# A change to a kernel

A Trainium2 kernel in Tile. Each change is traced through the code before it is run; then its result is given, and at the end why.

## The inputs

From the reference program:

~~~python
D_MODEL = 1024
BATCH = 1
SEQ = 2048
DEPTH = 1
DEC_BATCH = 1
DEC_SEQ = 32
PAST_LEN = 512
CHUNK = 64
D_MIX = D_MODEL
D_POOL = D_MIX // 2
D_HG = D_MIX - D_POOL
POOL_WINDOWS = (2, 4, 8, 16)
N_POOL_GROUPS = len(POOL_WINDOWS)
POOL_GROUP = D_POOL // N_POOL_GROUPS
POOL_HIST = max(POOL_WINDOWS) - 1
HG_HEAD_DIM = 128
HG_HEADS = D_HG // HG_HEAD_DIM
D_IN = D_POOL + 4 * D_HG
D_FF = -(-8 * D_MODEL // (3 * 256)) * 256
EPS = 1e-6
kernel_name = "hymba_pool_hgrn2_stream_step"
_drawn_inputs = setup_inputs
def setup_inputs(seed: int = 0) -> dict:
    key = jax.random.key(seed)
    ks = jax.random.split(key, 20)
    f32 = jnp.float32
    def nrm(k, shape, scale):
        return jax.random.normal(k, shape, f32) * scale
    return {
        "x_prompt": nrm(ks[0], (BATCH, SEQ, D_MODEL), 1.0),
        "x_sample": nrm(ks[1], (DEC_BATCH, DEC_SEQ, D_MODEL), 1.0),
        "cache_pool": nrm(ks[2], (DEPTH, DEC_BATCH, POOL_HIST, D_POOL), 1.0),
        "state_hgrn": nrm(ks[3], (DEPTH, DEC_BATCH, HG_HEADS, HG_HEAD_DIM, HG_HEAD_DIM), 0.5),
        "g_pre_mix": 1.0 + nrm(ks[4], (DEPTH, D_MODEL), 0.05),
        "w_in": nrm(ks[5], (DEPTH, D_MODEL, D_IN), D_MODEL ** -0.5),
        "w_pool": nrm(ks[6], (DEPTH, N_POOL_GROUPS, POOL_GROUP, POOL_GROUP), POOL_GROUP ** -0.5),
        "pool_scale": 1.0 + nrm(ks[7], (DEPTH, D_POOL), 0.05),
        "lb_logits": nrm(ks[8], (DEPTH + 1, D_HG), 0.5),
        "g_hg_norm": 1.0 + nrm(ks[9], (DEPTH, HG_HEAD_DIM), 0.05),
        "w_out": nrm(ks[10], (DEPTH, D_MIX, D_MODEL), D_MIX ** -0.5),
        "g_post_mix": 1.0 + nrm(ks[11], (DEPTH, D_MODEL), 0.05),
        "g_pre_ffn": 1.0 + nrm(ks[12], (DEPTH, D_MODEL), 0.05),
        "w_gate": nrm(ks[13], (DEPTH, D_MODEL, D_FF), D_MODEL ** -0.5),
        "w_up": nrm(ks[14], (DEPTH, D_MODEL, D_FF), D_MODEL ** -0.5),
        "w_down": nrm(ks[15], (DEPTH, D_FF, D_MODEL), D_FF ** -0.5),
        "g_post_ffn": 1.0 + nrm(ks[16], (DEPTH, D_MODEL), 0.05),
    }
def setup_inputs(seed=0):
    import zlib
    import numpy as np
    out = dict(_drawn_inputs(seed))
    spreads = {}
    factors = {}
    for name, (base, spread) in spreads.items():
        noise = np.random.default_rng([zlib.crc32(name.encode()), seed]).standard_normal(out[name].shape)
        drawn = base * np.exp(spread * noise) if base else spread * noise
        out[name] = __import__('jax').numpy.asarray(drawn.astype(out[name].dtype))
    for name, factor in factors.items():
        out[name] = (out[name] * factor).astype(out[name].dtype)
    return out
~~~

## The kernel

This version passes the check below. Parts that the changes do not touch are left out, as marked.

~~~python
from contextlib import ExitStack
import numpy as np
import concourse.bass as bass
import concourse.tile as tile
from concourse import mybir
F32 = mybir.dt.float32
F32R = mybir.dt.float32r
BF16 = mybir.dt.bfloat16
I32 = mybir.dt.int32
AF = mybir.ActivationFunctionType
ALU = mybir.AluOpType
PSUM = bass.MemoryType.PSUM
P = 128
D = 1024
KD = D // P
NH = 4
DFF = 2816
NJ = DFF // P
SEQ = 2048
HALF = 1024
NS = 32
HIST = 15
WINDOWS = (2, 4, 8, 16)
EPS = 1e-6
NWHL = 5
NSB = 4
LOOK = 1
TMAX = HALF + NS
CHUNK = 128
NCH = HALF // CHUNK
C_ID = 0
C_MASK = P
NGRP = 6
C_RC = C_MASK + NGRP * 64
C_END = C_RC + 4 * 16
def shape_constants():
# ... lines 37 to 44 left out
    for lev in (1, 2, 3, 4):
        h = 1 << lev
        tr = t[(t // h) % 2 == 1]
        m.append((s[:, None] // (2 * h) == tr[None, :] // (2 * h)) & ((s[:, None] // h) % 2 == 0))
    for i, mm in enumerate(m):
        c[:, C_MASK + 64 * i:C_MASK + 64 * (i + 1)] = np.tile(mm.astype(np.float32), (1, 4))
    for g, w in enumerate(WINDOWS):
        c[:, C_RC + 16 * g:C_RC + 16 * (g + 1)] = 1.0 / np.minimum(np.arange(16) + 1, w).astype(np.float32)[None, :]
    return c
def MANUAL(nc):
    return {mybir.EngineType.PE}
def body(tc, ins, outs, cst):
    nc = tc.nc
    ctx = ExitStack()
    with ctx:
        CP = ctx.enter_context(tc.tile_pool(name="cp", bufs=1))
        XP = ctx.enter_context(tc.tile_pool(name="xp", bufs=16))
        ZP = ctx.enter_context(tc.tile_pool(name="zp", bufs=20))
        WP = ctx.enter_context(tc.tile_pool(name="wp", bufs=3))
        SP = ctx.enter_context(tc.tile_pool(name="sp", bufs=2))
        MM = ctx.enter_context(tc.tile_pool(name="mm", bufs=4, space=PSUM))
        AX = ctx.enter_context(tc.tile_pool(name="ax", bufs=4, space=PSUM))
        DP = ctx.enter_context(tc.tile_pool(name="dp", bufs=1, space=bass.MemoryType.DRAM))
        def ztile(name, shape=None, dt=F32):
            return ZP.tile(shape or [P, TMAX], dt, tag="z", name=name)
        def xtile(name):
            return XP.tile([P, TMAX], F32R, tag="x", name=name)
        def mmbank(name="mmb"):
            return MM.tile([P, 512], F32, tag="mm", name=name)
        def axbank(name="axb"):
            return AX.tile([P, 512], F32, tag="ax", name=name)
        def small(name, shape, bufs=4, dt=F32):
            return SP.tile(shape, dt, tag=name, name=name, bufs=bufs)
        def t2(name, shape=None):
            return SP.tile(shape or [P, 512], F32, tag="t2", name=name, bufs=5)
        cons = CP.tile([P, C_END], F32, name="cons")
        nc.sync.dma_start(out=cons, in_=cst)
        ident = cons[:, C_ID:C_ID + P]
        x_p = ins["x_prompt"][0]
        x_s = ins["x_sample"][0]
        w_in = ins["w_in"][0]
        w_out = ins["w_out"][0]
        w_gate = ins["w_gate"][0]
        w_up = ins["w_up"][0]
# ... lines 89 to 91 left out
        vec = CP.tile([P, 32], F32, name="vec")
        for ap, r0, n in ((ins["g_pre_mix"], 0, 8), (ins["g_pre_ffn"], 8, 8), (ins["pool_scale"], 16, 4),
                          (ins["lb_logits"], 20, 8), (ins["g_hg_norm"], 28, 1)):
# ... lines 95 to 99 left out
        lbt = CP.tile([P, 5, 4], F32, name="lbt")
        la, lz = vec[:, 20:24], vec[:, 24:28]
        nc.vector.tensor_tensor(lbt[:, 0], la, lz, ALU.max)
        nc.vector.tensor_tensor(lbt[:, 1], la, lbt[:, 0], ALU.subtract)
        nc.vector.tensor_tensor(lbt[:, 2], lz, lbt[:, 0], ALU.subtract)
        nc.scalar.activation(lbt[:, 1:3], lbt[:, 1:3], AF.Exp)
        nc.vector.tensor_tensor(lbt[:, 2], lbt[:, 1], lbt[:, 2], ALU.add)
        nc.vector.reciprocal(lbt[:, 2], lbt[:, 2])
        nc.vector.tensor_tensor(lbt[:, 3], lbt[:, 1], lbt[:, 2], ALU.mult)
        nc.vector.tensor_scalar(lbt[:, 4], lbt[:, 3], -1.0, 1.0, ALU.mult, ALU.add)
        lb, oml = lbt[:, 3], lbt[:, 4]
        gpm = CP.tile([P, D], F32, name="gpm")
        gpf = CP.tile([P, D], F32, name="gpf")
        nhalf = CP.tile([P, 4], F32, name="nhalf")
        nc.gpsimd.memset(nhalf, -0.5)
        wpool = CP.tile([P, 4, P], F32, name="wpool")
        hist = CP.tile([P, 4, 16], F32, name="hist")
        shist = CP.tile([P, 4, 16], F32, name="shist")
        attn = [CP.tile([P, 4, P], F32, name=f"attn{i}") for i in range(2)]
        cmp_ = [CP.tile([P, 4, 32], F32, name=f"cmp{i}") for i in range(2)]
        cmps = CP.tile([32, 1, 32], F32, name="cmps")
        for tl in attn + cmp_ + [cmps]:
            nc.gpsimd.memset(tl, 0.0)
        nc.vector.memset(hist, 0.0)
        state = [CP.tile([P, P], F32, name=f"state{h}") for h in range(NH)]
        x1d = DP.tile([SEQ + NS, D], F32, name="x1d")
        def late_constants():
            nc.sync.dma_start(out=gpm, in_=ins["g_post_mix"][0:1, :].broadcast_to([P, D]))
            nc.sync.dma_start(out=gpf, in_=ins["g_post_ffn"][0:1, :].broadcast_to([P, D]))
            nc.sync.dma_start(out=wpool, in_=ins["w_pool"][0].rearrange("g c d -> c g d"))
            cachet = ztile("cachet", [HIST, 512])
            nc.sync.dma_start(out=cachet, in_=ins["cache_pool"][0, 0])
            cps = axbank("cps")
            for g in range(4):
                nc.tensor.transpose(cps[:, 16 * g:16 * g + HIST], cachet[:, g * P:(g + 1) * P], ident[0:HIST, 0:HIST])
            nc.vector.tensor_copy(shist[:, :, 0:HIST], cps[:, 0:64].rearrange("p (g t) -> p g t", g=4)[:, :, 0:HIST])
        class Pace:
            t = 0.0
            tasks = []
        def tick(ns):
            Pace.t += ns
        def mm(out, l, r, start, stop, ns):
            nc.tensor.matmul(out, l, r, start=start, stop=stop)
            Pace.t += ns
        def rcost(n):
            return max(107.0, n / 2.4 + 2.5)
        class Task:
            def __init__(self, gen, delay=0.0, after=None):
                self.gen, self.ready, self.after, self.done = gen, Pace.t + delay, after, False
                Pace.tasks.append(self)
            def step(self):
                try:
                    self.ready = Pace.t + next(self.gen)
                except StopIteration:
                    self.done = True
                    Pace.tasks.remove(self)
            def finish(self):
                if self.after is not None and not self.after.done:
                    self.after.finish()
                while not self.done:
                    self.step()
        def poll():
            for tk in list(Pace.tasks):
                if tk.done or (tk.after is not None and not tk.after.done):
                    continue
                if tk.ready <= Pace.t:
                    tk.step()
        def split(raw, zslot=False):
            pool, tag, kw = (ZP, "z", {}) if zslot else (WP, "whl", {"bufs": NWHL})
            hi = pool.tile([P, KD * P], F32R, tag=tag, name="whi", **kw)
            lo = pool.tile([P, KD * P], F32R, tag=tag, name="wlo", **kw)
            nc.scalar.copy(hi, raw)
            nc.gpsimd.tensor_tensor(lo, raw, hi.bitcast(F32), ALU.subtract)
            return raw, hi, lo
        def load_cols(w, c0, zslot=False):
            raw = WP.tile([P, KD * P], F32, tag="wraw", name="wraw")
            nc.sync.dma_start(out=raw.rearrange("p (k c) -> p k c", c=P), in_=w[:, c0:c0 + P].rearrange("(k p) c -> p k c", p=P))
            return split(raw, zslot)
        def load_rows2(w, k, c0):
            raw = WP.tile([P, 2 * 512], F32, tag="wraw", name="wrow")
            nc.sync.dma_start(out=raw.rearrange("p (k c) -> p k c", c=512),
                              in_=w[k * P:(k + 2) * P, c0:c0 + 512].rearrange("(k p) c -> p k c", p=P))
            return split(raw)
        def load_down(j, rawz):
            raw = ztile("wdr", [P, D]) if rawz else WP.tile([P, D], F32, tag="wraw", name="wdr")
            nc.sync.dma_start(out=raw, in_=w_down[j * P:(j + 1) * P, :])
            return split(raw, True)
        class Stream:
            items = []
            got = []
            used = 0
        def want(fn):
            Stream.items.append(fn)
        def ahead(n):
            while len(Stream.got) < min(n, len(Stream.items)):
                Stream.got.append(Stream.items[len(Stream.got)]())
        def take():
            i = Stream.used
            Stream.used += 1
            ahead(i + 1 + LOOK)
            r = Stream.got[i]
            Stream.got[i] = None
            return r
        def gemm_cols(w, act, n0, n1, ps):
            _, hi, lo = w
            n = n1 - n0
            cnt = 3 * len(act)
            i = 0
            for k, (ah, al) in enumerate(act):
                wh, wl = hi[:, k * P:(k + 1) * P], lo[:, k * P:(k + 1) * P]
                for a, b in ((wh, ah), (wh, al), (wl, ah)):
                    mm(ps[:, 0:n], a, b[:, n0:n1], i == 0, i == cnt - 1, rcost(n))
                    i += 1
                poll()
        def rms_stats(src, r):
            st = small("st", [P, 3], bufs=8)
            junk = SP.tile([P, D], BF16, tag="junk", name="junk", bufs=1)
            nc.scalar.activation(junk[0:r], src, AF.Square, accum_out=st[0:r, 0:1])
            nc.gpsimd.tensor_scalar(st[0:r, 1:2], st[0:r, 0:1], 1.0 / D, EPS, ALU.mult, ALU.add)
            nc.gpsimd.tensor_tensor(st[0:r, 2:3], st[0:r, 1:2], nhalf[0:r, 0:1], ALU.pow)
            return st[0:r, 2:3]
        def to_channels(tiles, dst, gcol, col0):
            for k in range(KD):
                ps = axbank("tps")
                for i, xn in enumerate(tiles):
                    nc.tensor.transpose(ps[:, i * P:(i + 1) * P], xn[:, k * P:(k + 1) * P], ident)
                    tick(107)
                n = P * len(tiles)
                hi, lo = dst[k]
                nc.scalar.activation(hi[:, col0:col0 + n], ps[:, 0:n], AF.Copy, scale=gcol[:, k:k + 1])
                nc.vector.scalar_tensor_tensor(lo[:, col0:col0 + n], ps[:, 0:n], gcol[:, k:k + 1],
                                               hi[:, col0:col0 + n].bitcast(F32), ALU.mult, ALU.subtract)
                yield 700.0
        def sample_to_channels(xn, dst, gcol, raw):
            ps = axbank("stps")
            for k in range(KD):
                nc.tensor.transpose(ps[:, k * NS:(k + 1) * NS], xn[0:NS, k * P:(k + 1) * P], ident[0:NS, 0:NS])
                tick(60)
            nc.vector.tensor_tensor(raw, ps[:, 0:KD * NS].rearrange("p (k t) -> p k t", t=NS),
                                    gcol.unsqueeze(2).broadcast_to([P, KD, NS]), ALU.mult)
            for k in range(KD):
                hi, lo = dst[k]
                nc.scalar.copy(hi[:, HALF:TMAX], raw[:, k])
                nc.vector.tensor_tensor(lo[:, HALF:TMAX], raw[:, k], hi[:, HALF:TMAX].bitcast(F32), ALU.subtract)
        def sample_sum(dst, ps, nq):
            nc.vector.tensor_copy(dst, ps[0:32, :])
            for q in range(1, nq):
                nc.vector.tensor_tensor(dst, ps[32 * q:32 * q + 32, :], dst, ALU.add)
        def sample_mm(ps, i, n, l, r):
            q = i % 4
            mm(ps[32 * q:32 * q + 32, :], l, r, i < 4, i >= n - 4, 215.0)
        COL_Q, COL_F, COL_I, COL_G = 512, 1024, 1536, 2048
        KORDER = [4, 5, 6, 7, 2, 3, 0, 1]
        class Half:
            pass
        def make_half(B):
            S = Half()
            S.B = B
            S.T = TMAX if B else HALF
            S.tok0 = HALF if B else 0
            S.blocks = [(0, 352), (352, 704), (704, 1056)] if B else [(0, 512), (512, 1024)]
            S.lead = [(0, 256), (256, 512), (512, 784), (784, 1056)] if B else S.blocks
            if B:
                S.groups = [[0]] + [[j, j + 1] for j in range(1, 19, 2)] + [[19, 20, 21]]
            else:
                S.groups = [[j, j + 1, j + 2] for j in range(0, 18, 3)] + [[18, 19], [20, 21]]
            return S
        def front_norm(S, tg):
            if S.hT is None:
                S.hT = [(xtile(f"hThi{k}"), xtile(f"hTlo{k}")) for k in range(KD)]
                if S.B:
                    S.hsr = SP.tile([P, KD, NS], F32, tag="hs", name="hsr", bufs=1)
                    S.ysr = SP.tile([P, KD, NS], F32, tag="ysr", name="ysr", bufs=1)
            xs = []
            for i in range(4):
                xt = ztile("xt", [P, D])
                r0 = S.tok0 + (tg * 4 + i) * P
                nc.sync.dma_start(out=xt, in_=x_p[r0:r0 + P, :])
                r = rms_stats(xt, P)
                nc.vector.tensor_scalar(xt, xt, r, None, ALU.mult)
                xs.append(xt)
            xq = None
            if S.B and tg == 1:
                xq = ztile("xts", [NS, D])
                nc.sync.dma_start(out=xq, in_=x_s)
                r = rms_stats(xq, NS)
                nc.vector.tensor_scalar(xq, xq, r, None, ALU.mult)
            yield 7000.0
            yield from to_channels(xs, S.hT, g_pre, tg * 512)
            if xq is not None:
                sample_to_channels(xq, S.hT, g_pre, S.hsr)
        def front_loads(S):
            for tg in range(2):
                for k in range(0, KD, 2):
                    want(lambda k=k: load_rows2(w_in, k, COL_I))
            for h in range(NH):
                for c in (COL_F, COL_Q, COL_G):
                    want(lambda c=c, h=h: load_cols(w_in, c + h * P))
            for g in (3, 2, 1, 0):
                want(lambda g=g: load_cols(w_in, g * P))
            for tg in range(2):
                for dh in range(2):
                    for ki in range(0, KD, 2):
                        want(lambda ki=ki, dh=dh: load_rows2(w_out, KORDER[ki], dh * 512))
            for j in S.groups[0] + S.groups[1]:
                pass
        def values(S, tg):
            va, vb = ztile("va", [P, 2, 512]), ztile("vb", [P, 2, 512])
            S.vt += [va[:, 0], va[:, 1], vb[:, 0], vb[:, 1]]
            smp = S.B and tg == 1
            pss = [mmbank("vps") for _ in range(4)]
            sps = axbank("vsps") if smp else None
            for k in range(0, KD, 2):
                raw, hi, lo = take()
                for kk in range(2):
                    ah, al = S.hT[k + kk]
                    cs = slice(kk * 512, kk * 512 + 512)
                    for i in range(4):
                        ts = slice((tg * 4 + i) * P, (tg * 4 + i + 1) * P)
                        for n, (a, b) in enumerate(((ah, hi), (ah, lo), (al, hi))):
                            mm(pss[i], a[:, ts], b[:, cs], k + kk == 0 and n == 0, k + kk == KD - 1 and n == 2, rcost(512))
                        poll()
                    if smp:
                        sample_mm(sps, k + kk, KD, S.hsr[:, k + kk, :], raw[:, cs])
            for i in range(4):
                if i % 2:
                    nc.vector.tensor_copy(S.vt[tg * 4 + i], pss[i])
                else:
                    nc.scalar.copy(S.vt[tg * 4 + i], pss[i])
            if smp:
                S.vs = small("vs", [NS, 512], bufs=1)
                sample_sum(S.vs, sps, 4)
        def head_products(S, h):
            H = Half()
# ... lines 334 to 362 left out
            S.hgrn = task
        def put_y(S, k, cols, raw):
            hi, lo = S.y[k]
            nc.scalar.copy(hi[:, cols], raw)
            nc.vector.tensor_tensor(lo[:, cols], raw, hi[:, cols].bitcast(F32), ALU.subtract)
        def hgrn(S, H, h):
            B, T = S.B, S.T
# ... lines 370 to 375 left out
            if B:
                blks.append((NCH, 0, gb[1][0:32, 384:480]))
            def group(goff, src, pick):
                for c, j, out in blks:
                    c0 = c * P + 32 * j
                    mm(out[:, goff:goff + 16], k_t[:, c0:c0 + 32], pick(src[:, c0:c0 + 32]), True, True, 34.0)
            def half_of(L):
                return lambda ap: ap.rearrange("p (a two l) -> p a two l", two=2, l=L)[:, :, 1, :]
            toff = 0
            def merge(m, tcur):
                nonlocal toff
                L = 1 << m
# ... lines 388 to 398 left out
            def masked(dst, bank, col0, nch, r):
                bv = bank[0:r, col0:col0 + 96 * nch].rearrange("p (c x) -> p c x", x=96)
                for i in range(NGRP):
# ... lines 402 to 406 left out
                    else:
                        L = 1 << (i - 1)
# ... lines 409 to 412 left out
            STEP = 2600.0
# ... lines 414 to 457 left out
            def out_stage(ops, nch, r):
                st = small("ost", [P, 3, 4], bufs=4)
                junk = SP.tile([P, D], BF16, tag="junk", name="junk", bufs=1)
                for c in range(nch):
                    nc.scalar.activation(junk[0:r, 0:P], ops[0:r, c * P:(c + 1) * P], AF.Square, accum_out=st[0:r, 0, c:c + 1])
                nc.gpsimd.tensor_scalar(st[0:r, 1, 0:nch], st[0:r, 0, 0:nch], 1.0 / P, EPS, ALU.mult, ALU.add)
                nc.gpsimd.tensor_tensor(st[0:r, 2, 0:nch], st[0:r, 1, 0:nch], nhalf[0:r, 0:nch], ALU.pow)
                on = t2("on", [P, 4, P])
                nc.vector.tensor_tensor(on[0:r, 0:nch], ops[0:r, 0:nch * P].rearrange("p (c v) -> p c v", v=P),
                                        st[0:r, 2, 0:nch].unsqueeze(2).broadcast_to([r, nch, P]), ALU.mult)
                return on
            def back(on, nch, r):
                yps = axbank("yps")
                for c in range(nch):
                    nc.tensor.transpose(yps[:, c * r:(c + 1) * r], on[0:r, c, :], ident[0:r, 0:r])
                    tick(107)
                return yps
# ... lines 475 to 540 left out
        def vs_of(S):
            return S.vs
        def pool_products(S, g):
            e_t = ztile("e_t")
            es = small("es", [P, 48], bufs=2) if S.B else None
            nc.vector.tensor_copy(e_t[:, 0:HIST], hist[:, g, 0:HIST])
            w = take()
            for n0, n1 in S.blocks:
                ps = mmbank()
                gemm_cols(w, S.hT, n0, n1, ps)
                m = min(n1, HALF) - n0
                nc.scalar.copy(e_t[:, HIST + n0:HIST + n0 + m], ps[:, 0:m])
                if n1 > HALF:
                    nc.vector.tensor_copy(es[:, HIST:HIST + NS], ps[:, m:m + NS])
            S.pool = Task(pool_mix(S, g, e_t, es), 8500.0, after=S.pool)
            pool_window(S, g, e_t, es)
        def pool_window(S, g, e_t, es):
            w = WINDOWS[g]
            def window(src, L, bufs, d, first):
                cur, lev = src, 1
                n = HIST + L
# ... lines 562 to 581 left out
        def pool_mix(S, g, e_t, es):
# ... lines 583 to 592 left out
            if S.B:
# ... lines 594 to 596 left out
                for src, off, out in ((e_t, HALF, outs[2]), (es, NS, outs[4])):
# ... lines 598 to 600 left out
                    npl = SP.tile([HIST, P], F32, tag="kds", name="npl", bufs=2)
                    nc.vector.tensor_copy(npl, ps[0:HIST, 0:P])
                    nc.sync.dma_start(out=out[0, 0, :, g * P:(g + 1) * P], in_=npl)
            return
            yield
        def project(S, tg):
            smp = S.B and tg == 1
            yms = [ztile("ym", [P, D]) for _ in range(4)]
            yss = ztile("yms", [NS, D]) if smp else None
            for dh in range(2):
                ds = slice(dh * 512, dh * 512 + 512)
                pss = [mmbank("ops") for _ in range(4)]
                sps = axbank("osps") if smp else None
                for ki in range(0, KD, 2):
                    k = KORDER[ki]
                    raw, hi, lo = take()
                    for kk in range(2):
                        ah, al = S.y[k + kk]
                        cs = slice(kk * 512, kk * 512 + 512)
                        for i in range(4):
                            ts = slice((tg * 4 + i) * P, (tg * 4 + i + 1) * P)
                            for n, (a, b) in enumerate(((ah, hi), (ah, lo), (al, hi))):
                                mm(pss[i], a[:, ts], b[:, cs], ki + kk == 0 and n == 0, ki + kk == KD - 1 and n == 2, rcost(512))
                            poll()
                        if smp:
                            sample_mm(sps, ki + kk, KD, S.ysr[:, k + kk, :], raw[:, cs])
                for i in range(4):
                    if i % 2:
                        nc.vector.tensor_copy(yms[i][:, ds], pss[i])
                    else:
                        nc.scalar.copy(yms[i][:, ds], pss[i])
                if smp:
                    sample_sum(yss[:, ds], sps, 4)
            S.post.append(Task(post(S, tg, yms, yss), 0.0, after=S.post[-1] if S.post else None))
        def post(S, tg, yms, yss):
            if S.h2T is None:
                S.h2T = [(xtile(f"h2hi{k}"), xtile(f"h2lo{k}")) for k in range(KD)]
                if S.B:
                    S.hs2 = SP.tile([P, KD, NS], F32, tag="hs", name="hs2", bufs=1)
            def one(ym, xsrc, r, row0):
                xh = [t2("xr") for _ in range(2)]
                for i in range(2):
                    nc.sync.dma_start(out=xh[i][0:r], in_=xsrc[:, i * 512:(i + 1) * 512])
                rs = rms_stats(ym, r)
                nc.vector.scalar_tensor_tensor(ym, ym, rs, gpm[0:r], ALU.mult, ALU.mult)
                for i in range(2):
                    nc.gpsimd.tensor_tensor(ym[:, i * 512:(i + 1) * 512], ym[:, i * 512:(i + 1) * 512], xh[i][0:r], ALU.add)
                nc.sync.dma_start(out=x1d[row0:row0 + r, :], in_=ym)
                rs = rms_stats(ym, r)
                nc.vector.tensor_scalar(ym, ym, rs, None, ALU.mult)
            for i in range(4):
                r0 = S.tok0 + (tg * 4 + i) * P
                one(yms[i], x_p[r0:r0 + P, :], P, r0)
            if yss is not None:
                one(yss, x_s, NS, SEQ)
            yield 15000.0 if yss is None else 17000.0
            yield from to_channels(yms, S.h2T, g_ffn, tg * 512)
            if yss is not None:
                sample_to_channels(yss, S.h2T, g_ffn, S.hs2)
        def ffn_loads(S):
            nlead = 2
            for j in range(NJ):
                for w in (w_gate, w_up):
                    want(lambda w=w, j=j: load_cols(w, j * P, zslot=(j == 1)))
        def gate_up(S, hid, hsm, j, wg, wu, n0, n1):
            n = n1 - n0
            psg = mmbank("psg")
            gemm_cols(wg, S.h2T, n0, n1, psg)
            psu = mmbank("psu")
            gemm_cols(wu, S.h2T, n0, n1, psu)
            sg = t2("sg")
            nc.scalar.activation(sg[:, 0:n], psg[:, 0:n], AF.Silu)
            hr = t2("hr")
            nc.vector.tensor_tensor(hr[:, 0:n], psu[:, 0:n], sg[:, 0:n], ALU.mult)
            hi, lo = hid[j]
            nc.scalar.copy(hi[:, n0:n1], hr[:, 0:n])
            nc.vector.tensor_tensor(lo[:, n0:n1], hr[:, 0:n], hi[:, n0:n1].bitcast(F32), ALU.subtract)
            if n1 > HALF:
                hsm[j] = small("hsm", [P, NS], bufs=4)
                nc.vector.tensor_copy(hsm[j], hr[:, HALF - n0:n])
        def finish(f, r, row0, out):
            xh = [t2("x1r") for _ in range(2)]
            for i in range(2):
                nc.sync.dma_start(out=xh[i][0:r], in_=x1d[row0:row0 + r, i * 512:(i + 1) * 512])
            rs = rms_stats(f[0:r], r)
            for i in range(2):
                ds = slice(i * 512, i * 512 + 512)
                nc.vector.scalar_tensor_tensor(f[0:r, ds], f[0:r, ds], rs, gpf[0:r, ds], ALU.mult, ALU.mult)
                eng = nc.gpsimd if i == 0 else nc.vector
                eng.tensor_tensor(f[0:r, ds], f[0:r, ds], xh[i][0:r], ALU.add)
                nc.sync.dma_start(out=out[:, ds], in_=f[0:r, ds])
        def ffn(S, on_last):
            B = S.B
# ... lines 694 to 696 left out
            for gi, grp in enumerate(S.groups):
                hid, hsm, wd = {}, {}, {}
                last = gi == len(S.groups) - 1
                if gi == 0 and not B:
                    for j in (0, 1):
                        hid[j] = (ztile("hhi", dt=F32R), ztile("hlo", dt=F32R))
                    ws = {}
                    S.post[0].finish()
                    for j in (0, 1):
                        ws[j] = (take(), take())
                        gate_up(S, hid, hsm, j, *ws[j], *S.lead[0])
                    S.post[1].finish()
                    for j in (0, 1):
                        gate_up(S, hid, hsm, j, *ws[j], *S.lead[1])
                    todo = [j for j in grp if j > 1]
                elif gi == 0:
                    hid[0] = (ztile("hhi", dt=F32R), ztile("hlo", dt=F32R))
                    hid[1] = (ztile("hhi", dt=F32R), ztile("hlo", dt=F32R))
                    ws = {}
                    S.post[0].finish()
                    for j in (0, 1):
                        ws[j] = (take(), take())
                        for b in (0, 1):
                            gate_up(S, hid, hsm, j, *ws[j], *S.lead[b])
                    S.post[1].finish()
                    for j in (0, 1):
                        for b in (2, 3):
                            gate_up(S, hid, hsm, j, *ws[j], *S.lead[b])
                    started = {1: (hid[1], hsm[1])}
                    todo = []
                else:
                    todo = []
                    for j in grp:
                        if j in started:
                            hid[j], hsm[j] = started.pop(j)
                        else:
                            todo.append(j)
                for j in todo:
                    wg, wu = take(), take()
                    hid[j] = (ztile("hhi", dt=F32R), ztile("hlo", dt=F32R))
                    if j == (todo[-1] if last else todo[0]):
                        for jj in grp:
                            wd[jj] = load_down(jj, B and not last)
                    for n0, n1 in S.blocks:
                        gate_up(S, hid, hsm, j, wg, wu, n0, n1)
                for jj in grp:
                    if jj not in wd:
                        wd[jj] = load_down(jj, B and not last)
                if last:
                    on_last()
                if acc is None:
                    acc = [ztile("acc", [P, D]) for _ in range(8)]
                for t in range(8):
                    ts = slice(t * P, (t + 1) * P)
                    for dh in range(2):
                        ds = slice(dh * 512, dh * 512 + 512)
                        ps = mmbank("dps")
                        cnt = 3 * len(grp)
                        i = 0
                        for j in grp:
# ... lines 757 to 761 left out
                            poll()
                        if gi == 0:
                            nc.scalar.copy(acc[t][:, ds], ps)
                        else:
                            nc.vector.tensor_tensor(acc[t][:, ds], ps, acc[t][:, ds], ALU.add)
                    if last:
                        r0 = S.tok0 + t * P
                        finish(acc[t], P, r0, outs[0][0, r0:r0 + P, :])
                    if B and t == 0:
                        for j in grp:
                            for dh in range(2):
                                sample_mm(sacc[dh], j, NJ, hsm[j], wd[j][0][:, dh * 512:dh * 512 + 512])
                        if last:
                            facc = WP.tile([NS, D], F32, tag="wraw", name="facc")
                            for dh in range(2):
                                sample_sum(facc[:, dh * 512:dh * 512 + 512], sacc[dh], 4)
                            finish(facc, NS, SEQ, outs[1][0])
        halves = [make_half(False), make_half(True)]
        for S in halves:
            S.hT = S.h2T = S.hgrn = S.pool = S.vs = None
            S.vt, S.post = [], []
            S.y = [None] * KD
            S.d, S.ds = {}, {}
            front_loads(S)
            ffn_loads(S)
        def start_norms(S):
            S.norm = [Task(front_norm(S, 0))]
            S.norm.append(Task(front_norm(S, 1), 0.0, after=S.norm[0]))
        with tc.manual_schedule(engines=MANUAL(nc)):
            start_norms(halves[0])
            for i, S in enumerate(halves):
# ... lines 793 to 801 left out
                for g in (3, 2, 1, 0):
                    pool_products(S, g)
                S.hgrn.finish()
                S.pool.finish()
                for tg in range(2):
                    project(S, tg)
                ffn(S, (lambda: start_norms(halves[1])) if i == 0 else (lambda: None))
SCR = 1024
_OUTS = [((1, SEQ, D), "float32"), ((1, NS, D), "float32"), ((1, 1, HIST, 512), "float32"),
         ((1, 1, NH, P, P), "float32"), ((1, 1, HIST, 512), "float32"), ((1, 1, NH, P, P), "float32")]
def build(inputs):
    import concourse.bacc as _bacc
    nc = _bacc.Bacc("TRN2", target_bir_lowering=False, num_devices=1, dynamic_dma_scratch_size=SCR)
    arrays, args = {}, {}
    for name, a in inputs.items():
        a = np.ascontiguousarray(a)
        arrays[f"in_{name}_dram"] = a
        args[name] = nc.dram_tensor(f"in_{name}_dram", a.shape, mybir.dt.from_np(a.dtype), kind="ExternalInput").ap()
    c = shape_constants()
    arrays["shape_constants"] = c
    cst = nc.dram_tensor("shape_constants", c.shape, F32, kind="ExternalInput").ap()
    outs = [nc.dram_tensor(f"out_{i}_dram", s, mybir.dt.from_np(np.dtype(d)), kind="ExternalOutput").ap()
            for i, (s, d) in enumerate(_OUTS)]
    with tile.TileContext(nc) as tc:
        body(tc, args, outs, cst)
    return nc, arrays
def kernel(**inputs):
    from concourse.bass_utils import run_bass_kernel_spmd as _run
    nc, arrays = build(inputs)
    r = _run(nc, [arrays], core_ids=[0])
    return tuple(r.results[0][f"out_{i}_dram"] for i in range(len(_OUTS)))
~~~

## The check

Each version is built for the chip and then run in the instruction-level simulator with its race detector on. The run must end, and the outputs must be finite and agree with the reference within bounds. A version can fail by a data race, a semaphore race, a deadlock, NaN or inf, wrong values, a read of memory that it has not written, or a refusal by the build. The simulator fills memory that was never written with NaN and refuses most reads of bytes that still belong to an earlier tile. Tile gives a tile its slot at its first write; tiles of one tag take their slots in the order in which the code first writes them, while other ready work may be reordered; a deadlock over slots is found when the kernel is built.

## Change 1, to the kernel above

~~~diff
--- before.py
+++ after.py
@@ -22,9 +22,10 @@
 HIST = 15
 WINDOWS = (2, 4, 8, 16)
 EPS = 1e-6
-NWHL = 5
+NWHL = 6
 NSB = 4
 LOOK = 1
+LOOKRAW = 2
 TMAX = HALF + NS
 CHUNK = 128
 NCH = HALF // CHUNK
@@ -52,7 +53,7 @@
         c[:, C_RC + 16 * g:C_RC + 16 * (g + 1)] = 1.0 / np.minimum(np.arange(16) + 1, w).astype(np.float32)[None, :]
     return c
 def MANUAL(nc):
-    return {mybir.EngineType.PE}
+    return {mybir.EngineType.PE, mybir.EngineType.Activation, mybir.EngineType.DVE, mybir.EngineType.Pool}
 def body(tc, ins, outs, cst):
     nc = tc.nc
     ctx = ExitStack()
@@ -108,8 +109,6 @@
         nc.vector.tensor_tensor(lbt[:, 3], lbt[:, 1], lbt[:, 2], ALU.mult)
         nc.vector.tensor_scalar(lbt[:, 4], lbt[:, 3], -1.0, 1.0, ALU.mult, ALU.add)
         lb, oml = lbt[:, 3], lbt[:, 4]
-        gpm = CP.tile([P, D], F32, name="gpm")
-        gpf = CP.tile([P, D], F32, name="gpf")
         nhalf = CP.tile([P, 4], F32, name="nhalf")
         nc.gpsimd.memset(nhalf, -0.5)
         wpool = CP.tile([P, 4, P], F32, name="wpool")
@@ -124,8 +123,6 @@
         state = [CP.tile([P, P], F32, name=f"state{h}") for h in range(NH)]
         x1d = DP.tile([SEQ + NS, D], F32, name="x1d")
         def late_constants():
-            nc.sync.dma_start(out=gpm, in_=ins["g_post_mix"][0:1, :].broadcast_to([P, D]))
-            nc.sync.dma_start(out=gpf, in_=ins["g_post_ffn"][0:1, :].broadcast_to([P, D]))
             nc.sync.dma_start(out=wpool, in_=ins["w_pool"][0].rearrange("g c d -> c g d"))
             cachet = ztile("cachet", [HIST, 512])
             nc.sync.dma_start(out=cachet, in_=ins["cache_pool"][0, 0])
@@ -133,6 +130,10 @@
             for g in range(4):
                 nc.tensor.transpose(cps[:, 16 * g:16 * g + HIST], cachet[:, g * P:(g + 1) * P], ident[0:HIST, 0:HIST])
             nc.vector.tensor_copy(shist[:, :, 0:HIST], cps[:, 0:64].rearrange("p (g t) -> p g t", g=4)[:, :, 0:HIST])
+        def row_vector(v):
+            t = CP.tile([P, D], F32, tag="gv", name="gv", bufs=1)
+            nc.sync.dma_start(out=t, in_=ins[v][0:1, :].broadcast_to([P, D]))
+            return t
         class Pace:
             t = 0.0
             tasks = []
@@ -169,36 +170,43 @@
             hi = pool.tile([P, KD * P], F32R, tag=tag, name="whi", **kw)
             lo = pool.tile([P, KD * P], F32R, tag=tag, name="wlo", **kw)
             nc.scalar.copy(hi, raw)
-            nc.gpsimd.tensor_tensor(lo, raw, hi.bitcast(F32), ALU.subtract)
+            nc.vector.tensor_tensor(lo, raw, hi.bitcast(F32), ALU.subtract)
             return raw, hi, lo
-        def load_cols(w, c0, zslot=False):
+        def raw_cols(w, c0):
             raw = WP.tile([P, KD * P], F32, tag="wraw", name="wraw")
             nc.sync.dma_start(out=raw.rearrange("p (k c) -> p k c", c=P), in_=w[:, c0:c0 + P].rearrange("(k p) c -> p k c", p=P))
-            return split(raw, zslot)
-        def load_rows2(w, k, c0):
+            return raw
+        def raw_rows2(w, k, c0):
             raw = WP.tile([P, 2 * 512], F32, tag="wraw", name="wrow")
             nc.sync.dma_start(out=raw.rearrange("p (k c) -> p k c", c=512),
                               in_=w[k * P:(k + 2) * P, c0:c0 + 512].rearrange("(k p) c -> p k c", p=P))
-            return split(raw)
-        def load_down(j, rawz):
+            return raw
+        def raw_down(j, rawz):
             raw = ztile("wdr", [P, D]) if rawz else WP.tile([P, D], F32, tag="wraw", name="wdr")
             nc.sync.dma_start(out=raw, in_=w_down[j * P:(j + 1) * P, :])
-            return split(raw, True)
+            return raw
         class Stream:
             items = []
-            got = []
+            nraw = 0
+            nsplit = 0
             used = 0
-        def want(fn):
-            Stream.items.append(fn)
+        def want(fn, zslot=False):
+            Stream.items.append([fn, zslot])
         def ahead(n):
-            while len(Stream.got) < min(n, len(Stream.items)):
-                Stream.got.append(Stream.items[len(Stream.got)]())
-        def take():
+            its = Stream.items
+            while Stream.nraw < min(n + LOOKRAW, len(its)):
+                its[Stream.nraw][0] = its[Stream.nraw][0]()
+                Stream.nraw += 1
+            while Stream.nsplit < min(n, len(its)):
+                i = Stream.nsplit
+                its[i] = split(*its[i])
+                Stream.nsplit += 1
+        def take(look=LOOK):
             i = Stream.used
             Stream.used += 1
-            ahead(i + 1 + LOOK)
-            r = Stream.got[i]
-            Stream.got[i] = None
+            ahead(i + 1 + look)
+            r = Stream.items[i]
+            Stream.items[i] = None
             return r
         def gemm_cols(w, act, n0, n1, ps):
             _, hi, lo = w
@@ -211,13 +219,18 @@
                     mm(ps[:, 0:n], a, b[:, n0:n1], i == 0, i == cnt - 1, rcost(n))
                     i += 1
                 poll()
-        def rms_stats(src, r):
-            st = small("st", [P, 3], bufs=8)
+        def sumsq(src, r, st):
             junk = SP.tile([P, D], BF16, tag="junk", name="junk", bufs=1)
-            nc.scalar.activation(junk[0:r], src, AF.Square, accum_out=st[0:r, 0:1])
-            nc.gpsimd.tensor_scalar(st[0:r, 1:2], st[0:r, 0:1], 1.0 / D, EPS, ALU.mult, ALU.add)
-            nc.gpsimd.tensor_tensor(st[0:r, 2:3], st[0:r, 1:2], nhalf[0:r, 0:1], ALU.pow)
-            return st[0:r, 2:3]
+            nc.scalar.activation(junk[0:r, 0:src.shape[1]], src, AF.Square, accum_out=st)
+        def rstd_of(st, r, split2=False):
+            if split2:
+                nc.gpsimd.tensor_scalar(st[0:r, 2:3], st[0:r, 1:2], 1.0 / D, st[0:r, 2:3], ALU.mult, ALU.add)
+            else:
+                nc.gpsimd.tensor_scalar(st[0:r, 2:3], st[0:r, 0:1], 1.0 / D, EPS, ALU.mult, ALU.add)
+            nc.gpsimd.tensor_tensor(st[0:r, 3:4], st[0:r, 2:3], nhalf[0:r, 0:1], ALU.pow)
+            return st[0:r, 3:4]
+        def new_stat():
+            return small("st", [P, 4], bufs=11)
         def to_channels(tiles, dst, gcol, col0):
             for k in range(KD):
                 ps = axbank("tps")
@@ -275,34 +288,38 @@
                 xt = ztile("xt", [P, D])
                 r0 = S.tok0 + (tg * 4 + i) * P
                 nc.sync.dma_start(out=xt, in_=x_p[r0:r0 + P, :])
-                r = rms_stats(xt, P)
-                nc.vector.tensor_scalar(xt, xt, r, None, ALU.mult)
-                xs.append(xt)
-            xq = None
+                xs.append((xt, P))
             if S.B and tg == 1:
                 xq = ztile("xts", [NS, D])
                 nc.sync.dma_start(out=xq, in_=x_s)
-                r = rms_stats(xq, NS)
-                nc.vector.tensor_scalar(xq, xq, r, None, ALU.mult)
-            yield 7000.0
+                xs.append((xq, NS))
+            yield 4000.0 if S.B else 0.0
+            rs = []
+            for xt, r in xs:
+                st = new_stat()
+                sumsq(xt, r, st[0:r, 0:1])
+                rs.append(rstd_of(st, r))
+            for (xt, r), q in zip(xs, rs):
+                nc.vector.tensor_scalar(xt, xt, q, None, ALU.mult)
+            xq = xs[4][0] if len(xs) > 4 else None
+            xs = [x for x, _ in xs[:4]]
+            yield 6000.0
             yield from to_channels(xs, S.hT, g_pre, tg * 512)
             if xq is not None:
                 sample_to_channels(xq, S.hT, g_pre, S.hsr)
         def front_loads(S):
             for tg in range(2):
                 for k in range(0, KD, 2):
-                    want(lambda k=k: load_rows2(w_in, k, COL_I))
+                    want(lambda k=k: raw_rows2(w_in, k, COL_I))
             for h in range(NH):
                 for c in (COL_F, COL_Q, COL_G):
-                    want(lambda c=c, h=h: load_cols(w_in, c + h * P))
+                    want(lambda c=c, h=h: raw_cols(w_in, c + h * P))
             for g in (3, 2, 1, 0):
-                want(lambda g=g: load_cols(w_in, g * P))
+                want(lambda g=g: raw_cols(w_in, g * P))
             for tg in range(2):
                 for dh in range(2):
                     for ki in range(0, KD, 2):
-                        want(lambda ki=ki, dh=dh: load_rows2(w_out, KORDER[ki], dh * 512))
-            for j in S.groups[0] + S.groups[1]:
-                pass
+                        want(lambda ki=ki, dh=dh: raw_rows2(w_out, KORDER[ki], dh * 512))
         def values(S, tg):
             va, vb = ztile("va", [P, 2, 512]), ztile("vb", [P, 2, 512])
             S.vt += [va[:, 0], va[:, 1], vb[:, 0], vb[:, 1]]
@@ -607,6 +624,7 @@
             smp = S.B and tg == 1
             yms = [ztile("ym", [P, D]) for _ in range(4)]
             yss = ztile("yms", [NS, D]) if smp else None
+            sts = [new_stat() for _ in range(5 if smp else 4)]
             for dh in range(2):
                 ds = slice(dh * 512, dh * 512 + 512)
                 pss = [mmbank("ops") for _ in range(4)]
@@ -625,51 +643,71 @@
                         if smp:
                             sample_mm(sps, ki + kk, KD, S.ysr[:, k + kk, :], raw[:, cs])
                 for i in range(4):
-                    if i % 2:
-                        nc.vector.tensor_copy(yms[i][:, ds], pss[i])
-                    else:
-                        nc.scalar.copy(yms[i][:, ds], pss[i])
+                    nc.vector.tensor_copy(yms[i][:, ds], pss[i])
+                    sumsq(pss[i], P, sts[i][:, dh:dh + 1])
                 if smp:
                     sample_sum(yss[:, ds], sps, 4)
-            S.post.append(Task(post(S, tg, yms, yss), 0.0, after=S.post[-1] if S.post else None))
-        def post(S, tg, yms, yss):
+                    sumsq(yss[:, ds], NS, sts[4][0:NS, dh:dh + 1])
+                if dh == 0:
+                    for i in range(5 if smp else 4):
+                        r = P if i < 4 else NS
+                        nc.gpsimd.tensor_scalar(sts[i][0:r, 2:3], sts[i][0:r, 0:1], 1.0 / D, EPS, ALU.mult, ALU.add)
+            S.post.append(Task(post(S, tg, yms, yss, sts), 0.0, after=S.post[-1] if S.post else None))
+        def post(S, tg, yms, yss, sts):
             if S.h2T is None:
                 S.h2T = [(xtile(f"h2hi{k}"), xtile(f"h2lo{k}")) for k in range(KD)]
                 if S.B:
                     S.hs2 = SP.tile([P, KD, NS], F32, tag="hs", name="hs2", bufs=1)
-            def one(ym, xsrc, r, row0):
+            its = []
+            for i in range(5 if yss is not None else 4):
+                ym, r = (yms[i], P) if i < 4 else (yss, NS)
+                r0 = S.tok0 + (tg * 4 + i) * P if i < 4 else SEQ
+                xsrc = x_p[r0:r0 + P, :] if i < 4 else x_s
+                its.append((ym, r, r0, xsrc, sts[i], rstd_of(sts[i], r, True)))
+            yield 600.0
+            st2 = []
+            for ym, r, r0, xsrc, st, rs in its:
                 xh = [t2("xr") for _ in range(2)]
                 for i in range(2):
-                    nc.sync.dma_start(out=xh[i][0:r], in_=xsrc[:, i * 512:(i + 1) * 512])
-                rs = rms_stats(ym, r)
-                nc.vector.scalar_tensor_tensor(ym, ym, rs, gpm[0:r], ALU.mult, ALU.mult)
-                for i in range(2):
-                    nc.gpsimd.tensor_tensor(ym[:, i * 512:(i + 1) * 512], ym[:, i * 512:(i + 1) * 512], xh[i][0:r], ALU.add)
-                nc.sync.dma_start(out=x1d[row0:row0 + r, :], in_=ym)
-                rs = rms_stats(ym, r)
-                nc.vector.tensor_scalar(ym, ym, rs, None, ALU.mult)
-            for i in range(4):
-                r0 = S.tok0 + (tg * 4 + i) * P
-                one(yms[i], x_p[r0:r0 + P, :], P, r0)
-            if yss is not None:
-                one(yss, x_s, NS, SEQ)
-            yield 15000.0 if yss is None else 17000.0
+                    ds = slice(i * 512, (i + 1) * 512)
+                    nc.sync.dma_start(out=xh[i][0:r], in_=xsrc[:, ds])
+                    nc.vector.scalar_tensor_tensor(ym[:, ds], ym[:, ds], rs, S.gpm[0:r, ds], ALU.mult, ALU.mult)
+                    eng = nc.gpsimd if i == 0 else nc.vector
+                    eng.tensor_tensor(ym[:, ds], ym[:, ds], xh[i][0:r], ALU.add)
+                nc.sync.dma_start(out=x1d[r0:r0 + r, :], in_=ym)
+                s2 = new_stat()
+                sumsq(ym, r, s2[0:r, 0:1])
+                st2.append(rstd_of(s2, r))
+                yield 1500.0
+            for i, (ym, r, r0, xsrc, st, rs) in enumerate(its):
+                if i % 2:
+                    nc.scalar.activation(ym, ym, AF.Copy, scale=st2[i])
+                else:
+                    nc.vector.tensor_scalar(ym, ym, st2[i], None, ALU.mult)
+            yield 4000.0
             yield from to_channels(yms, S.h2T, g_ffn, tg * 512)
             if yss is not None:
                 sample_to_channels(yss, S.h2T, g_ffn, S.hs2)
         def ffn_loads(S):
-            nlead = 2
-            for j in range(NJ):
-                for w in (w_gate, w_up):
-                    want(lambda w=w, j=j: load_cols(w, j * P, zslot=(j == 1)))
-        def gate_up(S, hid, hsm, j, wg, wu, n0, n1):
+            lead = [0, 1]
+            for gi, grp in enumerate(S.groups):
+                last = gi == len(S.groups) - 1
+                todo = lead + [j for j in grp if j not in lead] if gi == 0 else [j for j in grp if j not in lead]
+                for n, j in enumerate(todo):
+                    for w in (w_gate, w_up):
+                        want(lambda w=w, j=j: raw_cols(w, j * P), j == 1)
+                for j in grp:
+                    want(lambda j=j, rz=S.B and not last: raw_down(j, rz), True)
+        def gate_up(S, hid, hsm, j, wg, wu, n0, n1, more=False):
             n = n1 - n0
             psg = mmbank("psg")
             gemm_cols(wg, S.h2T, n0, n1, psg)
+            sg = t2("sg")
+            nc.scalar.activation(sg[:, 0:n], psg[:, 0:n], AF.Silu)
+            if more:
+                ahead(Stream.used + 2)
             psu = mmbank("psu")
             gemm_cols(wu, S.h2T, n0, n1, psu)
-            sg = t2("sg")
-            nc.scalar.activation(sg[:, 0:n], psg[:, 0:n], AF.Silu)
             hr = t2("hr")
             nc.vector.tensor_tensor(hr[:, 0:n], psu[:, 0:n], sg[:, 0:n], ALU.mult)
             hi, lo = hid[j]
@@ -678,11 +716,14 @@
             if n1 > HALF:
                 hsm[j] = small("hsm", [P, NS], bufs=4)
                 nc.vector.tensor_copy(hsm[j], hr[:, HALF - n0:n])
-        def finish(f, r, row0, out):
+        def finish(f, r, row0, out, gpf):
+            st = new_stat()
             xh = [t2("x1r") for _ in range(2)]
             for i in range(2):
                 nc.sync.dma_start(out=xh[i][0:r], in_=x1d[row0:row0 + r, i * 512:(i + 1) * 512])
-            rs = rms_stats(f[0:r], r)
+            sumsq(f[0:r], r, st[0:r, 0:1])
+            rs = rstd_of(st, r)
+            yield 2200.0
             for i in range(2):
                 ds = slice(i * 512, i * 512 + 512)
                 nc.vector.scalar_tensor_tensor(f[0:r, ds], f[0:r, ds], rs, gpf[0:r, ds], ALU.mult, ALU.mult)
@@ -703,7 +744,7 @@
                     ws = {}
                     S.post[0].finish()
                     for j in (0, 1):
-                        ws[j] = (take(), take())
+                        ws[j] = (take(1 - j), take(1 - j))
                         gate_up(S, hid, hsm, j, *ws[j], *S.lead[0])
                     S.post[1].finish()
                     for j in (0, 1):
@@ -715,7 +756,7 @@
                     ws = {}
                     S.post[0].finish()
                     for j in (0, 1):
-                        ws[j] = (take(), take())
+                        ws[j] = (take(1 - j), take(1 - j))
                         for b in (0, 1):
                             gate_up(S, hid, hsm, j, *ws[j], *S.lead[b])
                     S.post[1].finish()
@@ -734,15 +775,12 @@
                 for j in todo:
                     wg, wu = take(), take()
                     hid[j] = (ztile("hhi", dt=F32R), ztile("hlo", dt=F32R))
-                    if j == (todo[-1] if last else todo[0]):
-                        for jj in grp:
-                            wd[jj] = load_down(jj, B and not last)
                     for n0, n1 in S.blocks:
-                        gate_up(S, hid, hsm, j, wg, wu, n0, n1)
+                        gate_up(S, hid, hsm, j, wg, wu, n0, n1, n1 == S.T)
                 for jj in grp:
-                    if jj not in wd:
-                        wd[jj] = load_down(jj, B and not last)
+                    wd[jj] = take()
                 if last:
+                    gpf = row_vector("g_post_ffn")
                     on_last()
                 if acc is None:
                     acc = [ztile("acc", [P, D]) for _ in range(8)]
@@ -766,7 +804,7 @@
                             nc.vector.tensor_tensor(acc[t][:, ds], ps, acc[t][:, ds], ALU.add)
                     if last:
                         r0 = S.tok0 + t * P
-                        finish(acc[t], P, r0, outs[0][0, r0:r0 + P, :])
+                        S.fin.append(Task(finish(acc[t], P, r0, outs[0][0, r0:r0 + P, :], gpf)))
                     if B and t == 0:
                         for j in grp:
                             for dh in range(2):
@@ -775,11 +813,11 @@
                             facc = WP.tile([NS, D], F32, tag="wraw", name="facc")
                             for dh in range(2):
                                 sample_sum(facc[:, dh * 512:dh * 512 + 512], sacc[dh], 4)
-                            finish(facc, NS, SEQ, outs[1][0])
+                            S.fin.append(Task(finish(facc, NS, SEQ, outs[1][0], gpf)))
         halves = [make_half(False), make_half(True)]
         for S in halves:
             S.hT = S.h2T = S.hgrn = S.pool = S.vs = None
-            S.vt, S.post = [], []
+            S.vt, S.post, S.fin = [], [], []
             S.y = [None] * KD
             S.d, S.ds = {}, {}
             front_loads(S)
@@ -803,9 +841,12 @@
                     pool_products(S, g)
                 S.hgrn.finish()
                 S.pool.finish()
+                S.gpm = row_vector("g_post_mix")
                 for tg in range(2):
                     project(S, tg)
                 ffn(S, (lambda: start_norms(halves[1])) if i == 0 else (lambda: None))
+            for tk in halves[0].fin + halves[1].fin:
+                tk.finish()
 SCR = 1024
 _OUTS = [((1, SEQ, D), "float32"), ((1, NS, D), "float32"), ((1, 1, HIST, 512), "float32"),
          ((1, 1, NH, P, P), "float32"), ((1, 1, HIST, 512), "float32"), ((1, 1, NH, P, P), "float32")]
~~~

### Trace

1. The diff, in order.
- `NWHL` goes 5 to 6; `LOOKRAW = 2` is new.
- `MANUAL` adds Activation, DVE and Pool to PE.
- `gpm`/`gpf` leave pool CP; `row_vector` gives one slot under tag `gv`.
- `split` computes `lo` on VectorE. The loaders return raw tiles only; `Stream` keeps `nraw` and `nsplit`.
- `rms_stats` becomes `sumsq`, `rstd_of`, `new_stat` (tag `st`, 11 slots of [P,4]).
- `front_norm` batches loads, statistics and scaling.
- `project` squares from PSUM into `sts`; `post` is staged with yields.
- `ffn_loads` streams the down weights; `gate_up` moves `sg` up and may call `ahead`.
- `finish` becomes a Task with a yield; the ends of the halves are adapted.

2. Does the stream order match the takes? Half A: `lead` gives g0,u0,g1,u1, then `todo` adds g2,u2, then d0,d1,d2. `ffn` takes j=0, j=1, then `todo=[2]`, then `wd[jj] = take()` for 0,1,2. Half B: groups[0]=[0] gives g0,u0,g1,u1,d0; group [1,2] gives g2,u2,d1,d2, while `started` supplies hid[1]. Last groups [20,21] and [19,20,21] follow the same pattern. `want(..., j == 1)` and `want(..., True)` store the flag that `split(*its[i])` unpacks. Every index lines up.

3. Four engines in code order: can a slot wait close a cycle? With these engines in one code order, a first write is safe if the slot it needs is released by instructions emitted earlier; DMA stays free to move. So each tag is counted in emission order.

4. `whl`, 6 slots, two per item. In `for j in todo`, take wg (item i) splits i and i+1; take wu splits i+2: 6 slots. The `more` call, on `n1 == S.T`, does `ahead(Stream.used + 2)` and so splits i+3. It stands after the last `gemm_cols(wg, ...)`, so wg's pair is released by PE work already emitted. The next wu take splits i+4, into wu's pair, whose matmuls are all emitted. For the leads, `take(1 - j)` splits g1 early and u1 at its own take, both in z. No cycle over `whl`.

5. `wraw`, 3 slots. At take i, raws to i+3 are requested and splits to i+1 emitted. Split i+1 needs raw i+1, which needs raw i-2 released: its split and any `sample_mm` on it precede take i. Raws i+2 and i+3 may wait, but they are DMAs. For the last group of B, d19,d20,d21 sit in `wraw` until `sample_mm` at t==0; nothing is left in the stream, and `facc` is first written by `sample_sum` after those matmuls. That tag holds.

6. z, 20 slots. Middle group of A: hid 6, down hi/lo 6, acc 8, exactly 20. The new lookahead could overfill this by loading a later group's downs early. At take d2 it splits only the next g (`whl`); a later down is split no sooner than its own group's last u take, after the previous group's down matmuls. B: hid 4, d 2×3, acc 8 is 18; raw d1 requested at take d0 gives 4+3+1+8=16. Lead in B: hid 4, g1/u1 4, pending ym/yms at most 5 after `S.post[0].finish()`, raw d0 1. All fit.

7. z at the change of halves. A's last group: hid 4, wd 4, acc 8 plus four `xt` is 20. `front_norm(S, 1)` of B wants five tiles, only four of which norm 0 frees. Could ScalarE sit on `sumsq` of `xq` while the finish that frees an acc is behind it? Norm 0 spends 4000 + 6000 + about eight steps of 700, over 15 µs of Pace; one t is 12 matmuls of 216, about 2.6 µs. Norm 1 starts around t=6, its `sumsq` 4000 later, by which point finish tasks for the first t's, each yielding 2200, have emitted their last writes. acc[0] is free by then.

8. `st`, 11 slots. `project(0)` writes four; `post` 0, in `project(1)`, writes four `s2`, and `project(1)` writes up to five at its first evacuation: 13 in all. Are some freed? `post` 0's statistics and scalings take 0.6 + 4×1.5 + 4 µs, rounded up by the polls to about 14 µs, against 96 matmuls of 216, 20.7 µs, before that evacuation. So all eight have been read. `post` 1: five `sts` and five `s2`, 10. A finish adds one or two. The count stays below 11.

9. `t2`, 5 slots. `sg` is now live across polls inside the psu gemm. A `post` step then takes two `xr` and consumes them in that same step: three. `finish` holds two `x1r` across a yield; at t=0 of B, acc[0] and facc hold four together, and both end within t=1. Poll walks tasks in list order, so an older finish completes before a newer one starts when both are due. The slots suffice.

10. `gv`, one slot: gpm A, gpf A, gpm B, gpf B. gpf is loaded after `S.post[1].finish()`, so gpm's readers are emitted. gpm B follows the values, head and pool work, whose polls run A's remaining finishes. Tile waits for the old readers, and each view is written before its first read.

11. Values and operands. `sts[i][:,2] = st0/D + EPS` is emitted after dh==0; `rstd_of(..., True)` gives `st1/D + st2`, then pow -0.5: the mean over both halves plus EPS. Column 3 is written before it is returned. GpSimd touches only SBUF here; a [P,1] scalar in place is read before its own write per element. `sumsq(pss[i])` reads PSUM on ScalarE while VectorE copies the same bank. The Trainium skill's PSUM page makes simultaneous reads by two engines a collision, but Tile orders any same-bank pair of engines within a tensor. `scale=st2[i]` on a Copy is a [P,1] pointer like the one in `to_channels`; it hits only i=1 and 3, 128 rows. For `yss`, 32 rows are used throughout. `split` on VectorE has two inputs starting at partition 0, the same quadrant.

12. DRAM and space. `x1d` is still written in `post` before `finish` reads it in code order, and the tile tracks it. SBUF: -8192 (gpm, gpf) +4096 (gv) +4096 (whl) + `st` from 8×32 to 11×32, net +96 bytes per partition. The total includes left-out tiles and cannot be formed.

13. PSUM. `psg` is now read before `psu` is filled, and `ps` banks are evacuated in code order; `sacc` plus one `tps` stays under four. Tiles in the left-out hgrn and head lines cannot be counted under the wider manual order; that is the remaining doubt, with a slot deadlock the likeliest form of failure.

14. Weighing: no ordering gap, no unwritten read and no arithmetic slip was found. The riskiest new access is `sumsq` of B's `xq` in a z slot under in-order ScalarE; it is closed by `yield 4000.0 if S.B else 0.0` and `after=S.norm[0]`, which place it after A's first finishes. The forecast is a pass, with a build-time deadlock next.

Verdict before the run: it passes the check (chance of passing: 70 in 100).

### Result

The version passed the check.

## Why change 1 passed

A near version deadlocked:

~~~text
DeadlockException: Deadlock detected!
Tile whi_4016 (needed by I-4018, InstTensorCopy from kernel.py::172) is waiting for a slot of tag 'whl' of pool 'wp' (bufs=4); all of that tag's slots are held by whi_3828, whi_3874, wlo_3829, wlo_3875.
Tile tps_4079 (needed by I-4080, InstMatmult from kernel.py::238) is waiting for a slot of tag 'ax' of pool 'ax' (bufs=4); all of that tag's slots are held by tps_4036, tps_4046, tps_4056, tps_4066.
Tile wdr_4244 (needed by I-4245, InstDMACopy from kernel.py::186) is waiting for a slot of tag 'wraw' of pool 'wp' (bufs=3); all of that tag's slots are held by wdr_4014, wraw_3878, wraw_4008.
[cut]
~~~

From that version to this one (the hunks that bear on the fault; 13 others are left out):

~~~diff
--- before.py
+++ after.py
@@ -23,5 +23,5 @@
 WINDOWS = (2, 4, 8, 16)
 EPS = 1e-6
-NWHL = 4
+NWHL = 6
 NSB = 4
 LOOK = 1
@@ -202,8 +202,8 @@
                 its[i] = split(*its[i])
                 Stream.nsplit += 1
-        def take():
+        def take(look=LOOK):
             i = Stream.used
             Stream.used += 1
-            ahead(i + 1 + LOOK)
+            ahead(i + 1 + look)
             r = Stream.items[i]
             Stream.items[i] = None
@@ -743,5 +745,5 @@
                     S.post[0].finish()
                     for j in (0, 1):
-                        ws[j] = (take(), take())
+                        ws[j] = (take(1 - j), take(1 - j))
                         gate_up(S, hid, hsm, j, *ws[j], *S.lead[0])
                     S.post[1].finish()
~~~

The easiest place to break is the lead of half A. After its first blocks, g0 and u0 must stay in `whl` until `S.post[1].finish()` has filled the second half of `h2T`.

The near version called plain `take()` for u1, so `ahead` also split g2. Its `whl` had 4 slots, all held: whi_3828, wlo_3829, whi_3874 and wlo_3875, likely g0 and u0. The copy into whi_4016, likely g2's, then stopped ScalarE, which runs in code order. Behind it stand the `nc.scalar.activation` reads in `to_channels`, so four `tps` banks stayed held and tps_4079 stopped PE. The `gate_up` over `S.lead[1]`, whose matmuls release g0 and u0, comes later on PE, and the cycle closed. wdr_4244 only queues behind it.

Here `ws[j] = (take(1 - j), take(1 - j))` splits nothing past u1 before the post finishes. `NWHL = 6` also leaves two slots free, enough for g2's pair; by count either change alone breaks this cycle (not run).

The rule, from the code, the statement of the check and the message: on an engine in code order, a first write must not wait for slots whose release depends on that write or on work behind it.

On a chip. No chip run of this version is shown, and a pass in the simulator leaves that open.

The trace in hindsight. Step 4 decided it: "splits g1 early and u1 at its own take, both in z". It did not say that this keeps g2 out while g0 and u0 hold `whl`, and step 14 named `xq` as the riskiest access instead.

Step 6's "raw d1 requested at take d0 gives 4+3+1+8=16" is the count of B's first group. In B's middle groups the raw of the second down is requested no later than the take of the group's last g, and the `more` call before the take of the first down splits it: 4+3+3+8=18, still within 20.

Step 5 is false for j=1 of the lead: "At take i, raws to i+3" are i+2 there, with splits to i.

Step 8 miscounts in two places. The scalings of `post` are emitted before `yield 4000.0`, so those 4 µs do not belong to them. A finish on top of its 10 would give 11 or 12, not fewer than 11, but a half's finishes are queued only in its last group, after its `post` 1 has ended.

Steps 7 and 13 rest partly on left-out lines (the down matmuls in `ffn`, `sacc`, the head banks). The pass settles step 13's doubt over slots for the build.

To carry over. When more engines are put in code order and a weight lookahead is added, check each early split against slots whose remaining readers are emitted only after a forced `finish()`: the split must not need those slots, or must come later.
